# A change to a kernel

A Trainium2 kernel in Tile for eight cores. Each change is traced through the code before it is run; then its result is given, and at the end why.

## The reference

~~~python
import jax, jax.numpy as jnp
from jax import lax
import numpy as np
D_MODEL = 1024
BATCH = 1
SEQ = 1024
DEPTH = 1
CHUNK = 64
MIX_WIDTH = D_MODEL
CONV_WIDTH = MIX_WIDTH // 2
RET_WIDTH = MIX_WIDTH - CONV_WIDTH
RET_HEADS = 4
RET_HEAD_DIM = RET_WIDTH // RET_HEADS
CONV_KERNEL = 31
D_FF = 4 * D_MODEL
ROPE_BASE = 10000.0
EPS = 1e-6
IN_WIDTH = 2 * CONV_WIDTH + 4 * RET_WIDTH
kernel_name = "hybrid_conv_retention_encoder"
def rms_norm(x, g):
    xf = x.astype(jnp.float32)
    y = xf * lax.rsqrt(jnp.mean(xf * xf, axis=-1, keepdims=True) + EPS)
    return (y * g.astype(jnp.float32)).astype(x.dtype)
def layer_norm(x, g, b):
    xf = x.astype(jnp.float32)
    mu = jnp.mean(xf, axis=-1, keepdims=True)
    var = jnp.mean(jnp.square(xf - mu), axis=-1, keepdims=True)
    y = (xf - mu) * lax.rsqrt(var + EPS)
    return (y * g.astype(jnp.float32) + b.astype(jnp.float32)).astype(x.dtype)
def conv_group(u, w_dw, b_dw, ln_g, ln_b):
    a, gate = jnp.split(u, 2, axis=-1)
    h = a * jax.nn.sigmoid(gate)
    h = lax.conv_general_dilated(
        h, w_dw[:, None, :], window_strides=(1,),
        padding=[(CONV_KERNEL - 1, 0)],
        dimension_numbers=("NWC", "WIO", "NWC"),
        feature_group_count=CONV_WIDTH) + b_dw
    h = layer_norm(h, ln_g, ln_b)
    return jax.nn.silu(h)
def rotary(x, cos, sin):
    x1, x2 = jnp.split(x, 2, axis=-1)
    c = cos[None, :, None, :]
    s = sin[None, :, None, :]
    return jnp.concatenate([x1 * c - x2 * s, x1 * s + x2 * c], axis=-1)
def chunk_retention(q, k, v):
    b, s, h, d = q.shape
    n = s // CHUNK
    dt = q.dtype
    q = q.reshape(b, n, CHUNK, h, d)
    k = k.reshape(b, n, CHUNK, h, d)
    v = v.reshape(b, n, CHUNK, h, d)
    log_gamma = jnp.log(1.0 - jnp.exp2(-5.0 - jnp.arange(h, dtype=jnp.float32)))
    idx = jnp.arange(CHUNK, dtype=jnp.float32)
    dist = jnp.abs(idx[:, None] - idx[None, :])
    d_intra = jnp.exp(log_gamma[:, None, None] * dist[None]).astype(dt)
    w_key = jnp.exp(log_gamma[:, None] * (CHUNK - 1 - idx)[None]).astype(dt)
    w_qry = jnp.exp(log_gamma[:, None] * (idx + 1.0)[None]).astype(dt)
    g_chunk = jnp.exp(log_gamma * CHUNK).astype(dt)[None, :, None, None]
    scores = jnp.einsum("bnihd,bnjhd->bnhij", q, k) * d_intra
    o_intra = jnp.einsum("bnhij,bnjhe->bnihe", scores, v)
    kv = jnp.einsum("bnjhd,hj,bnjhe->nbhde", k, w_key, v)
    def step(state, kv_c):
        return state * g_chunk + kv_c, state
    _, s_prev = lax.scan(step, jnp.zeros((b, h, d, d), dt), kv)
    o_inter = jnp.einsum("bnihd,hi,nbhde->bnihe", q, w_qry, s_prev)
    return (o_intra + o_inter).reshape(b, s, h, d)
def retention_group(q, k, v, g, norm_g, cos, sin):
    b, s, _ = q.shape
    q = rotary(q.reshape(b, s, RET_HEADS, RET_HEAD_DIM), cos, sin)
    k = rotary(k.reshape(b, s, RET_HEADS, RET_HEAD_DIM), cos, sin) * (RET_HEAD_DIM ** -0.5)
    v = v.reshape(b, s, RET_HEADS, RET_HEAD_DIM)
    o = chunk_retention(q, k, v)
    o = rms_norm(o, norm_g.reshape(RET_HEADS, RET_HEAD_DIM))
    return o.reshape(b, s, RET_WIDTH) * jax.nn.silu(g)
def setup_float32(seed: int = 0) -> dict:
    key = jax.random.key(0)
    ks = jax.random.split(key, 16)
    f32 = jnp.float32
    nrm = lambda k, shape, scale: jax.random.normal(k, shape, f32) * scale
    return {
        "x": nrm(ks[0], (BATCH, SEQ, D_MODEL), 1.0),
        "norm1_g": 1.0 + nrm(ks[1], (DEPTH, D_MODEL), 0.02),
        "w_in": nrm(ks[2], (DEPTH, D_MODEL, IN_WIDTH), D_MODEL ** -0.5),
        "conv_w": nrm(ks[3], (DEPTH, CONV_KERNEL, CONV_WIDTH), CONV_KERNEL ** -0.5),
        "conv_b": nrm(ks[4], (DEPTH, CONV_WIDTH), 0.02),
        "conv_ln_g": 1.0 + nrm(ks[5], (DEPTH, CONV_WIDTH), 0.02),
        "conv_ln_b": nrm(ks[6], (DEPTH, CONV_WIDTH), 0.02),
        "ret_norm_g": 1.0 + nrm(ks[7], (DEPTH, RET_WIDTH), 0.02),
        "w_out": nrm(ks[8], (DEPTH, MIX_WIDTH, D_MODEL), MIX_WIDTH ** -0.5),
        "norm2_g": 1.0 + nrm(ks[9], (DEPTH, D_MODEL), 0.02),
        "w_ff1": nrm(ks[10], (DEPTH, D_MODEL, D_FF), D_MODEL ** -0.5),
        "w_ff2": nrm(ks[11], (DEPTH, D_FF, D_MODEL), D_FF ** -0.5),
        "final_g": 1.0 + nrm(ks[12], (D_MODEL,), 0.02),
    }
def reference_float32(x, norm1_g, w_in, conv_w, conv_b, conv_ln_g, conv_ln_b, ret_norm_g,
              w_out, norm2_g, w_ff1, w_ff2, final_g):
    s = x.shape[1]
    pos = jnp.arange(s, dtype=jnp.float32)
    inv_freq = ROPE_BASE ** (-jnp.arange(0, RET_HEAD_DIM, 2, dtype=jnp.float32) / RET_HEAD_DIM)
    ang = pos[:, None] * inv_freq[None, :]
    cos = jnp.cos(ang).astype(x.dtype)
    sin = jnp.sin(ang).astype(x.dtype)
    split_at = [2 * CONV_WIDTH + i * RET_WIDTH for i in range(4)]
    for l in range(DEPTH):
        h = rms_norm(x, norm1_g[l])
        u = h @ w_in[l]
        u_conv, q, k, v, g = jnp.split(u, split_at, axis=-1)
        a_out = conv_group(u_conv, conv_w[l], conv_b[l], conv_ln_g[l], conv_ln_b[l])
        b_out = retention_group(q, k, v, g, ret_norm_g[l], cos, sin)
        x = x + jnp.concatenate([a_out, b_out], axis=-1) @ w_out[l]
        h = rms_norm(x, norm2_g[l])
        x = x + jnp.square(jax.nn.relu(h @ w_ff1[l])) @ w_ff2[l]
    return rms_norm(x, final_g)
_first_inputs = setup_float32
def setup_float32(seed=0):
    import zlib
    import numpy as np
    out = dict(_first_inputs(seed))
    spreads = {}
    factors = {'norm1_g': 2.859,
     'conv_b': 15.958,
     'conv_ln_g': 46.488,
     'conv_ln_b': 52.475,
     'ret_norm_g': 20.415,
     'norm2_g': 10.484,
     'final_g': 8.263}
    for name, (base, spread) in spreads.items():
        noise = np.random.default_rng([zlib.crc32(name.encode()), seed]).standard_normal(out[name].shape)
        drawn = base * np.exp(spread * noise) if base else spread * noise
        out[name] = __import__('jax').numpy.asarray(drawn.astype(out[name].dtype))
    for name, factor in factors.items():
        out[name] = (out[name] * factor).astype(out[name].dtype)
    return out
_narrow_inputs = setup_float32
def setup_float32(seed=0):
    out = dict(_narrow_inputs(seed))
    wider = {'conv_ln_g': 4.18, 'conv_ln_b': 3.82, 'ret_norm_g': 3.73, 'final_g': 3.23}
    for name, times in wider.items():
        mean = out[name].mean()
        out[name] = (mean + times * (out[name] - mean)).astype(out[name].dtype)
    return out
_drawn_inputs = setup_float32
def setup_float32(seed=0):
    import zlib
    import numpy as np
    out = dict(_drawn_inputs(seed))
    spreads = {}
    factors = {}
    for name, (base, spread) in spreads.items():
        noise = np.random.default_rng([zlib.crc32(name.encode()), seed]).standard_normal(out[name].shape)
        drawn = base * np.exp(spread * noise) if base else spread * noise
        out[name] = __import__('jax').numpy.asarray(drawn.astype(out[name].dtype))
    for name, factor in factors.items():
        out[name] = (out[name] * factor).astype(out[name].dtype)
    return out
def setup_inputs():
    return {k: jnp.asarray(v).astype(jnp.bfloat16) for k, v in setup_float32(0).items()}
def reference(**inputs):
    out = reference_float32(**{k: v.astype(jnp.float32) for k, v in inputs.items()})
    return jax.tree.map(lambda v: v.astype(jnp.bfloat16), out)
~~~

## The kernel

This version passes the check below. Parts that the changes do not touch are left out, as marked.

~~~python
import numpy as np
import ml_dtypes
import concourse.bass as bass
from concourse import mybir
from concourse.libnrt import (
    get_dma_mask_from_physical,
    logical_to_physical_core_id,
    PhysicalAddress,
)
BF = mybir.dt.bfloat16
F32 = mybir.dt.float32
ALU = mybir.AluOpType
ACTF = mybir.ActivationFunctionType
ENG = mybir.EngineType
EPS = 1e-6
S, D, H, HD = 1024, 1024, 4, 128
NT = 31
P = 128
FF_LOC = 2048
# ... lines 20 to 26 left out
def _tables():
    pos = np.arange(S, dtype=np.float64)
    inv = 10000.0 ** (-np.arange(0, HD, 2, dtype=np.float64) / HD)
    ang = pos[:, None] * inv[None, :]
    lg = np.log(1.0 - np.exp2(-5.0 - np.arange(H, dtype=np.float64)))
    gq = np.exp(lg[None, :] * (pos[:, None] - 512.0))
    gk = np.exp(-lg[None, :] * (pos[:, None] - 512.0)) * HD ** -0.5
    j = np.arange(P)[:, None]
    i = np.arange(P)[None, :]
    ta = np.zeros((8, P, TA))
    tb = np.zeros((8, P, TB))
    for r in range(8):
        par = r % 2
        blocks = (r, r ^ 1)
        heads = (2 * par, 2 * par + 1)
        cs, sn = [], []
        for gt in (gk, gq):
            for b in blocks:
                rows = slice(b * P, (b + 1) * P)
                for h in heads:
                    cs.append(np.cos(ang[rows]) * gt[rows, h : h + 1])
                    sn.append(np.sin(ang[rows]) * gt[rows, h : h + 1])
        dm = []
        for h in heads:
            same = (j // 64) == (i // 64)
            dm.append(np.where(i >= j, 1.0, np.where(same, np.exp(2.0 * lg[h] * (j - i)), 0.0)))
        tb[r] = np.concatenate(cs + sn + dm, axis=1)
        mask = np.zeros((P, 16))
        for s in range(8):
            mask[:, s] = float(s % 2 == par and s // 2 < r // 2)
        mask[0:32, 8] = float(blocks[0] > 0)
        mask[32:64, 8] = float(blocks[1] > 0)
        mask[:, 9] = par
        mask[:, 10] = 1 - par
        own = [2 * par, 2 * par + 1, 2 - 2 * par, 3 - 2 * par]
        order = list(range(8)) + [8 + g * 4 + o for g in range(3) for o in own]
        perm = np.zeros((P, 24))
        for c, o in enumerate(order):
            perm[o, c] = 1.0
        sel = np.zeros((P, 62))
        for a in range(2):
            for t in range(NT):
                sel[t * 4 + 2 * par + a, a * NT + t] = 0.5
        ta[r] = np.concatenate([np.eye(P), np.tile(np.eye(64), (2, 1)), mask, perm, sel], axis=1)
    f = ml_dtypes.bfloat16
    return ta.reshape(8 * P, TA).astype(f), tb.reshape(8 * P, TB).astype(f)
def _peer(arm, rank):
    base = arm.logical - arm.logical % 8
    phys = logical_to_physical_core_id(base + rank, arm.node_id_4, trn_type="TRN2")
    pa = PhysicalAddress.from_phys(phys % 128, node_id=arm.node_id_4)
    mask = get_dma_mask_from_physical(arm.pa.phys, pa.phys)
    return pa, mask
def kernel(tc, ins, outs):
    nc = tc.nc
    out = outs[0]
    V, A, G, T = nc.vector, nc.scalar, nc.gpsimd, nc.tensor
    MUL, ADD, SUB = ALU.mult, ALU.add, ALU.subtract
    groups = [list(range(8))]
    ta_np, tb_np = _tables()
    taba = nc.inline_tensor(ta_np, name="taba")
    tabb = nc.inline_tensor(tb_np, name="tabb")
    pid = nc.partition_id()
    par = pid % 2
    npar = (pid + 1) % 2
    row0 = pid * P
    prow0 = (pid // 2) * 256 + npar * P
    halo0 = ((pid + 7) % 8) * P + 96
    phalo0 = (((pid // 2) * 2 + npar + 7) % 8) * P + 96
    x = ins["x"]
    w_in = ins["w_in"][0]
    def gate(ins_, *after):
        for a in after:
            tc.add_manual_dep(
                ins_.ins,
                a.ins.name,
                mybir.DependencyInfo(mybir.DependencyClass.Sync, mybir.DependencyReason.DATA),
                reason="load after",
            )
    from contextlib import ExitStack
    with ExitStack() as es:
        es.enter_context(nc.allow_low_precision("bf16 matmul operands"))
# ... lines 108 to 120 stand in the diff
        crecv = S_([P, 256], "crecv")
        rrecv = S_([P, 2, P], "rrecv")
        hpar = S_([P, 8, P], "hpar")
        fpar = S_([P, D], "fpar")
        gat = S_([P, 8, D], "gat")
        es.enter_context(
            tc.manual_schedule(engines={ENG.PE, ENG.Activation, ENG.DVE, ENG.SP, ENG.Pool})
        )
        ca = S_([P, TA], "ca")
        cb = S_([P, TB], "cb")
        xo = S_([P, 2, D], "xo")
        xh = S_([64, D], "xh")
        n1r = S_([8, P], "n1r")
        prow = S_([20, P], "prow")
        cbr = S_([1, 256], "cbr")
        cwr = S_([124, P], "cwr")
        wkv = wp.tile([P, 8, 2, 256], BF, name="wkv", tag="wkv")
        wq = wp.tile([P, 8, 256], BF, name="wq")
        wg = wp.tile([P, 8, 256], BF, name="wg")
        wag = wp.tile([P, 8, 2, 256], BF, name="wag", tag="wag")
        wo = wp.tile([P, 8, D], BF, name="wo")
        w1 = wp.tile([P, 8, FF_LOC], BF, name="w1")
        w2 = wp.tile([P, 16, D], BF, name="w2")
        ld = nc.sync.dma_start
        ld(out=xo[:, 0], in_=x[0, bass.ds(row0, P), :])
        nc.scalar.dma_start(out=ca[:], in_=taba[bass.ds(row0, P), :])
        nc.scalar.dma_start(out=n1r[:], in_=ins["norm1_g"].rearrange("o (a c) -> (o a) c", c=P))
        ld(out=xo[:, 1], in_=x[0, bass.ds(prow0, P), :])
        wkv_src = w_in[:, 1536:2560].rearrange("(k p) (t c) -> p k t c", p=P, c=512)
        def wkv_load(hf):
            for t in range(2):
                ld(out=wkv[:, 4 * hf : 4 * hf + 4, t], in_=wkv_src[:, 4 * hf : 4 * hf + 4, t, bass.ds(par * 256, 256)])
        wkv_load(0)
        ld(out=cwr[:], in_=ins["conv_w"].rearrange("o t (a c) -> (o t a) c", c=P))
        wkv_load(1)
        ld(out=xh[0:32], in_=x[0, bass.ds(halo0, 32), :])
        ld(out=xh[32:64], in_=x[0, bass.ds(phalo0, 32), :])
        ld(out=cb[:], in_=tabb[bass.ds(row0, P), :])
        ld(out=wq[:], in_=w_in[:, 1024:1536].rearrange("(k p) c -> p k c", p=P)[:, :, bass.ds(par * 256, 256)])
        wag_src = w_in[:, 0:1024].rearrange("(k p) (t c) -> p k t c", p=P, c=512)
        for t in (1, 0):
            ld(out=wag[:, :, t], in_=wag_src[:, :, t, bass.ds(par * 256, 256)])
        ld(out=wg[:], in_=w_in[:, 2560:3072].rearrange("(k p) c -> p k c", p=P)[:, :, bass.ds(par * 256, 256)])
        for k, (nm, n) in enumerate([("norm2_g", 8), ("conv_ln_g", 4), ("conv_ln_b", 4), ("ret_norm_g", 4)]):
            o = [0, 8, 12, 16][k]
            ld(out=prow[o : o + n, :], in_=ins[nm].rearrange("o (a c) -> (o a) c", c=P))
        ld(out=cbr[:], in_=ins["conv_b"][:, bass.ds(par * 256, 256)])
        cosT = cb[:, 0:512].rearrange("p (h c) -> p h c", c=64)
        sinT = cb[:, 512:1024].rearrange("p (h c) -> p h c", c=64)
        dm = cb[:, 1024:1280].rearrange("p (h c) -> p h c", c=P)
        ident = ca[:, 0:128]
        r64 = ca[:, 128:192]
        msk = ca[:, 192:208]
        perm = ca[0:20, 208:228]
        selw = ca[0:124, 232:294]
        warm = S_([P, 1], "warm", F32)
        V.memset(warm[:], 0.0)
        A.activation(warm[:], warm[:], ACTF.Silu)
        zer = S_([P, 512], "zer")
        V.memset(zer[:], 0.0)
        onesf = S_([P, P], "onesf", F32)
        V.memset(onesf[:], 1.0)
        ones1 = S_([1, P], "ones1")
        V.memset(ones1[:], 1.0)
        mh = S_([P, 4], "mh", F32)
        V.memset(mh[:], -0.5)
        V.memset(gat[:, 0:4], 0.0)
        G.memset(gat[:, 4:8], 0.0)
        def rsq(dst, src, n=1):
            G.tensor_scalar(dst, src, EPS, None, ADD)
            G.tensor_tensor(dst, dst, mh[0 : dst.shape[0], 0:n], ALU.pow)
        def sumsq(junk, src, scale, acc):
            V.scalar_tensor_tensor(junk, src, scale, src, MUL, MUL, accum_out=acc)
        with tc.collective(
            replica_groups=groups,
            shared_outs=[sall[:], crecv[:], rrecv[:], hpar[:], fpar[:], gat[:]],
            sems=7,
        ) as cc:
            s_state, s_c, s_r, s_h, s_f, s_g0, s_g1 = cc.sems
            def to_peer(dst, src, sem):
                for arm in tc.SwitchCoreId(engines=[ENG.Pool], n=128):
                    pa, mask = _peer(arm, (arm.logical % 8) ^ 1)
                    cc.remote_dma(dst, src, remote_sem=sem, pid=pa.pnc, routing_id=pa.rid, dma_engine_mask=mask)
                    cc.wait_inc(sem, mask.bit_count(), acquire=[dst])
            pwm = bank("pwm")
            for _ in range(7):
                T.matmul(pwm[:], zer[:, 0:P], zer[:], start=True, stop=True)
            xg = S_([P, 8, 320], "xg")
            xg4 = xg[:].rearrange("p k (b c) -> p k b c", b=2)
            ss1 = S_([P, 2], "ss1", F32)
            r1 = S_([P, 2], "r1", F32)
            junk = S_([P, D], "junk")
            g1 = S_([P, 8], "g1", F32)
            tp1 = bank("tp1")
            tx = [tbank("tx0"), tbank("tx1")]
            for b in range(2):
                for k in range(8):
                    T.transpose(tx[b][:, k, :], xo[:, b, k * P : (k + 1) * P], ident)
                if b == 0:
                    T.matmul(tp1[:, 0:8], n1r[:], ident[0:8, 0:8], start=True, stop=True)
                    V.tensor_copy(g1[:], tp1[:, 0:8])
                A.activation(junk[:], xo[:, b], ACTF.Square, scale=1.0 / 32, accum_out=ss1[:, b : b + 1])
                for q in range(2):
                    ks = slice(4 * q, 4 * q + 4)
                    if b and q:
                        for k in range(4, 8):
                            A.activation(xg4[:, k, b, 32:160], tx[b][:, k, :], ACTF.Copy, scale=g1[:, k : k + 1])
                    else:
                        V.tensor_tensor(
                            xg4[:, ks, b, 32:160], tx[b][:, ks, :], g1[:, ks].unsqueeze(2).to_broadcast([P, 4, P]), MUL
                        )
            rsq(r1[:], ss1[:], 2)
            mskf = S_([P, 16], "mskf", F32)
            V.tensor_copy(mskf[:], msk)
            T.matmul(tp1[:, 64:126], cwr[:], selw, start=True, stop=True)
            wT = S_([P, 2, NT], "wT")
            V.tensor_copy(wT[:].rearrange("p a t -> p (a t)"), tp1[:, 64:126])
            w64 = S_([P, 2, NT, 64], "w64")
            def w64_build(ct):
                G.tensor_tensor(
                    w64[:, ct],
                    r64.unsqueeze(1).to_broadcast([P, NT, 64]),
                    wT[:, ct].unsqueeze(2).to_broadcast([P, NT, 64]),
                    MUL,
                )
            w64_build(0)
            kq = S_([P, 8, P], "kq")
            rot = S_([P, 8, P], "rot")
            tA = S_([P, 8, P], "tA")
            tB = S_([P, 8, P], "tB")
            vb = S_([P, 4, P], "vb")
            def rotary(sl):
                q4 = kq[:, sl].rearrange("p h (t c) -> p h t c", t=2)
                a4 = tA[:, sl].rearrange("p h (t c) -> p h t c", t=2)
                b4 = tB[:, sl].rearrange("p h (t c) -> p h t c", t=2)
                o4 = rot[:, sl].rearrange("p h (t c) -> p h t c", t=2)
                c3, s3 = cosT[:, sl], sinT[:, sl]
                V.tensor_tensor(a4, q4, c3.unsqueeze(2).to_broadcast([P, 4, 2, 64]), MUL)
                V.tensor_tensor(b4[:, :, 0, :], q4[:, :, 1, :], s3, MUL)
                V.tensor_tensor(b4[:, :, 1, :], q4[:, :, 0, :], s3, MUL)
                V.tensor_tensor(o4[:, :, 0, :], a4[:, :, 0, :], b4[:, :, 0, :], SUB)
                V.tensor_tensor(o4[:, :, 1, :], a4[:, :, 1, :], b4[:, :, 1, :], ADD)
            def flat(ap):
                return ap.rearrange("p a c -> p (a c)")
            for b in range(2):
                pkv = bank("pkv")
                for k in range(8):
                    T.matmul(
                        pkv[:],
                        xg[:, k, b * 160 + 32 : b * 160 + 160],
                        wkv[:, k].rearrange("p t c -> p (t c)"),
                        start=k == 0,
                        stop=k == 7,
                    )
                A.activation(flat(kq[:, 2 * b : 2 * b + 2]), pkv[:, 0:256], ACTF.Copy, scale=r1[:, b : b + 1])
                V.tensor_scalar(flat(vb[:, 2 * b : 2 * b + 2]), pkv[:, 256:512], r1[:, b : b + 1], None, MUL)
            rotary(slice(0, 4))
            th = tbank("th")
            for k in range(8):
                T.transpose(th[:, k, 0:64], xh[:, k * P : (k + 1) * P], ident[0:64, 0:64])
            V.tensor_tensor(
                xg4[:, :, :, 0:32],
                th[:, :, 0:64].rearrange("p k (b c) -> p k b c", b=2),
                g1[:].unsqueeze(2).unsqueeze(3).to_broadcast([P, 8, 2, 32]),
                MUL,
            )
            ssh = S_([64, 1], "ssh", F32)
            A.activation(junk[0:64, :], xh[:], ACTF.Square, scale=1.0 / 32, accum_out=ssh[:])
            rh = S_([64, 1], "rh", F32)
            rsq(rh[:], ssh[:])
            G.tensor_tensor(rh[:], rh[:], mskf[0:64, 8:9], MUL)
            w64_build(1)
            dg = S_([P, 2, P], "dg", F32)
            dgh = S_([64, 64], "dgh", F32)
# ... lines 295 to 313 stand in the diff
                for b in range(2):
                    T.matmul(
                        pT[:, h * P : (h + 1) * P], rot[:, 2 * b + h, :], vb[:, 2 * b + h, :], start=b == 0, stop=b == 1
                    )
            for c in range(4):
                T.matmul(pS[:, c * P : (c + 1) * P], rot[:, c, :], vb[:, c, :], start=True, stop=True)
            st_mine = S_([P, 256], "st_mine")
            A.activation(st_mine[:], pT[:, 0:256], ACTF.Copy)
            inc_s = cc.remote_dma_broadcast_einops(
                sall[:], st_mine[:], remote_sem=s_state, repeat="R p f -> S p R f"
            )
            trig_s = cc.last_trigger
            cc.wait_inc(s_state, inc_s, acquire=[sall[:]])
            for a, base in ((2, 512), (3, 512), (0, 0), (1, 0)):
                off = (par if a % 2 == 0 else npar) * 256 + base
                d = ld(
                    out=wo[:, 2 * a : 2 * a + 2, :],
                    in_=ins["w_out"][0][bass.ds(off, 256), :].rearrange("(k p) c -> p k c", p=P),
                )
                gate(d, trig_s)
            w1s = ins["w_ff1"][0].rearrange("(k p) c -> p k c", p=P)
            w2s = ins["w_ff2"][0].rearrange("(k p) c -> p k c", p=P)
            for f in range(2):
                ld(out=w1[:, :, f * 512 : (f + 1) * 512], in_=w1s[:, :, f * 512 : (f + 1) * 512])
            mI = S_([P, 8, P], "mI")
            G.tensor_tensor(
                mI[:], ident.unsqueeze(1).to_broadcast([P, 8, P]), msk[:, 0:8].unsqueeze(2).to_broadcast([P, 8, P]), MUL
            )
            rotary(slice(4, 8))
# ... lines 343 to 360 stand in the diff
                    T.matmul(pr3[:, :, 32:160], onesf[:], dg[:], start=True, stop=True)
                    T.matmul(
# ... lines 363 to 382 stand in the diff
                psc[:].rearrange("p (b h c) -> p b (h c)", b=2, c=P),
# ... lines 384 to 540 stand in the diff
                gate(d, x2_i)
            ld(out=fg[:], in_=ins["final_g"][:].unsqueeze(0).to_broadcast([P, D]))
            ss2 = S_([P, 1], "ss2", F32)
            r2 = S_([P, 1], "r2", F32)
# ... lines 545 to 566 stand in the diff
            for b, q in ((1, 0), (1, 1), (0, 2), (1, 2), (0, 3), (1, 3)):
                ff1(b, q)
            fsend = S_([P, D], "fsend", tag="mI")
            for n in range(2):
                pp = bank("pp")
                for f in range(16):
                    T.matmul(pp[:], hid[:, 1, f, :], w2[:, f, n * 512 : (n + 1) * 512], start=f == 0, stop=f == 15)
                A.activation(fsend[:, n * 512 : (n + 1) * 512], pp[:], ACTF.Copy)
            to_peer(fpar[:], fsend[:], s_f)
            yp = wp.tile([P, 2, D], F32, name="yp", tag="wag")
            y, pre = yp[:, 0], yp[:, 1]
            ss3 = S_([P, 3], "ss3", F32)
            e3 = S_([P, 1], "e3", F32)
            V.scalar_tensor_tensor(pre, fpar[:], r2[:], x2[:], MUL, ADD)
            for c, (n0, nn) in enumerate(((0, 512), (512, 256), (768, 256))):
                ns = slice(n0, n0 + nn)
                pp = bank("pp")
                for f in range(16):
                    T.matmul(pp[:, 0:nn], hid[:, 0, f, :], w2[:, f, ns], start=f == 0, stop=f == 15)
                V.scalar_tensor_tensor(y[:, ns], pp[:, 0:nn], r2[:], pre[:, ns], MUL, ADD)
                A.activation(junk[:, ns], y[:, ns], ACTF.Square, scale=1.0 / 32, accum_out=ss3[:, c : c + 1])
                V.tensor_tensor(y[:, ns], y[:, ns], fg[:, ns], MUL)
                if c == 1:
                    V.scalar_tensor_tensor(e3[:], ss3[:, 0:1], EPS, ss3[:, 1:2], ADD, ADD)
            r3 = S_([P, 1], "r3", F32)
            G.tensor_tensor(r3[:], ss3[:, 2:3], e3[:], ADD)
            G.tensor_tensor(r3[:], r3[:], mh[:, 0:1], ALU.pow)
            fin = [S_([P, 512], f"fin{n}", tag=("zer", "sm")[n]) for n in range(2)]
            V.tensor_scalar(fin[0][:], y[:, 0:512], r3[:], None, MUL)
            A.activation(fin[1][:], y[:, 512:1024], ACTF.Copy, scale=r3[:])
            for arm in tc.SwitchCoreId(engines=[ENG.Pool], n=128):
                r = arm.logical % 8
                pa, mask = _peer(arm, 0)
                tot = 0
                if r == 0:
                    base = arm.logical - arm.logical % 8
                    for o in range(8):
                        srcp = logical_to_physical_core_id(base + o, arm.node_id_4, trn_type="TRN2")
                        tot += get_dma_mask_from_physical(srcp % 128, arm.pa.phys).bit_count()
                for n in range(2):
                    cc.remote_dma(
                        gat[:, r, n * 512 : (n + 1) * 512],
                        fin[n][:],
                        remote_sem=(s_g0, s_g1)[n],
                        pid=pa.pnc,
                        routing_id=pa.rid,
                        dma_engine_mask=mask,
                    )
                if r == 0:
                    for n in range(2):
                        cc.wait_inc((s_g0, s_g1)[n], tot, acquire=[gat[:, :, n * 512 : (n + 1) * 512]])
            for n in range(2):
                ld(
                    out=out[0].rearrange("(r p) c -> p r c", p=P)[:, :, n * 512 : (n + 1) * 512],
                    in_=gat[:, :, n * 512 : (n + 1) * 512],
                )
~~~

## The check

Each version is built for the chip and then run in the instruction-level simulator with its race detector on. The run must end, and the outputs must be finite and agree with the reference within bounds. A version can fail by a data race, a semaphore race, a deadlock, NaN or inf, wrong values, a read of memory that it has not written, or a refusal by the build. The simulator fills memory that was never written with NaN and refuses most reads of bytes that still belong to an earlier tile. Tile gives a tile its slot at its first write; tiles of one tag take their slots in the order in which the code first writes them, while other ready work may be reordered; a deadlock over slots is found when the kernel is built. The race detector takes semaphore waits and drains, with what follows from them, as order. Queue order serves between TensorE's matmuls and transposes, except in the row-tile case below; on another engine it does not order a compute instruction's write after an earlier compute instruction's read, whatever the distance. It also counts as data races, when nothing orders them, two engines on one PSUM bank and 32-partition quadrant, reads included; two matmuls from different row tiles of one tiling mode into one bank and quadrant; and two Pool instructions in which different Q7 cores both read or both write the same 16 partitions, the cores being counted from each operand's start partition. A wait on an engine's compute instruction covers its earlier compute instructions. Most reads of SBUF or PSUM bytes last written under another tensor's name are refused, padding included.

## Change 1, to the kernel above

~~~diff
--- before.py
+++ after.py
@@ -108,13 +108,11 @@
         wp = es.enter_context(tc.tile_pool(name="wp", bufs=1))
         sp = es.enter_context(tc.tile_pool(name="sp", bufs=1))
         rp = es.enter_context(tc.tile_pool(name="rp", bufs=2))
-        pm = es.enter_context(tc.tile_pool(name="pm", bufs=4, space=bass.MemoryType.PSUM))
-        pt = es.enter_context(tc.tile_pool(name="pt", bufs=2, space=bass.MemoryType.PSUM))
-        pc = es.enter_context(tc.tile_pool(name="pc", bufs=1, space=bass.MemoryType.PSUM))
+        pm = es.enter_context(tc.tile_pool(name="pm", bufs=8, space=bass.MemoryType.PSUM))
         def bank(name):
             return pm.tile([P, 512], F32, name=name, tag="mm")
         def tbank(name):
-            return pt.tile([P, 8, P], BF, name=name, tag="tp")
+            return pm.tile([P, 8, P], BF, name=name, tag="mm")
         def S_(shape, name, dt=BF, tag=None):
             return sp.tile(shape, dt, name=name, tag=tag or name)
         sall = S_([P, 8, 256], "sall")
@@ -295,19 +293,13 @@
             for b in range(2):
                 V.tensor_scalar(dg[:, b], ident, r1[:, b : b + 1], None, MUL)
             V.tensor_scalar(dgh[:], ident[0:64, 0:64], rh[:], None, MUL)
-            pq = bank("pq")
+            pq = [bank("pq0"), bank("pq1")]
             for b in range(2):
                 for k in range(8):
                     T.matmul(
-                        pq[:, b * 256 : b * 256 + 256],
-                        xg[:, k, b * 160 + 32 : b * 160 + 160],
-                        wq[:, k, :],
-                        start=k == 0,
-                        stop=k == 7,
-                    )
-                A.activation(
-                    flat(kq[:, 4 + 2 * b : 6 + 2 * b]), pq[:, b * 256 : b * 256 + 256], ACTF.Copy, scale=r1[:, b : b + 1]
-                )
+                        pq[b][:, 0:256], xg[:, k, b * 160 + 32 : b * 160 + 160], wq[:, k, :], start=k == 0, stop=k == 7
+                    )
+                A.activation(flat(kq[:, 4 + 2 * b : 6 + 2 * b]), pq[b][:, 0:256], ACTF.Copy, scale=r1[:, b : b + 1])
             pS = bank("pS")
             pT = bank("pT")
             for h in range(2):
@@ -343,18 +335,17 @@
             sS = S_([P, 512], "sS")
             A.activation(sS[:], pS[:], ACTF.Copy)
             hT = S_([P, 2, 320], "hT")
-            pcv = [pc.tile([P, 2, 256], F32, name=f"pcv{i}") for i in range(2)]
-            tqk = tbank("tqk")
-            qkT = S_([P, 8, P], "qkT")
             rbc = S_([P, 320], "rbc", F32)
-            def inproj(ps, ct, half):
+            def inproj(ct, half):
+                ps = bank("pag")
                 for k in range(8):
                     T.matmul(
                         ps[:, 0:320], wag[:, k, half, ct * P : (ct + 1) * P], xg[:, k, :], start=k == 0, stop=k == 7
                     )
+                return ps
+            qkT = S_([P, 8, P], "qkT")
             for ct in range(2):
-                pag = [bank("pga"), bank("pgb")]
-                inproj(pag[1], ct, 1)
+                pgt = inproj(ct, 1)
                 if ct == 0:
                     pr = bank("pr")
                     pr3 = pr[:, 0:320].rearrange("p (b c) -> p b c", b=2)
@@ -363,20 +354,28 @@
                         pr3[:, :, 0:32], onesf[0:64, :], dgh[:].rearrange("p (b c) -> p b c", b=2), start=True, stop=True
                     )
                     A.activation(rbc[:], pr[:, 0:320], ACTF.Copy)
-                inproj(pag[0], ct, 0)
+                    tqk = tbank("tqk")
+                    for h in range(8):
+                        T.transpose(tqk[:, h, :], rot[:, h, :], ident)
+                pa_ = inproj(ct, 0)
                 gg = rp.tile([P, 320], BF, name="gg")
                 aa = rp.tile([P, 320], BF, name="aa")
                 tg = rp.tile([P, 320], BF, name="tg")
-                V.tensor_tensor(gg[:], pag[1][:, 0:320], rbc[:], MUL)
+                V.tensor_tensor(gg[:], pgt[:, 0:320], rbc[:], MUL)
                 A.activation(tg[:], gg[:], ACTF.Tanh, scale=0.5)
-                V.tensor_tensor(aa[:], pag[0][:, 0:320], rbc[:], MUL)
+                V.tensor_tensor(aa[:], pa_[:, 0:320], rbc[:], MUL)
                 V.scalar_tensor_tensor(hT[:, ct, :], tg[:], 1.0, aa[:], ADD, MUL)
-            for h in range(8):
-                T.transpose(tqk[:, h, :], rot[:, h, :], ident)
-            A.activation(flat(qkT[:]), flat(tqk[:]), ACTF.Copy)
+                if ct == 0:
+                    A.activation(flat(qkT[:]), flat(tqk[:]), ACTF.Copy)
+            pst0 = bank("pst0")
+            for r in range(8):
+                T.matmul(pst0[:, 0:256], mI[:, r, :], sall[:, r, :], start=r == 0, stop=r == 7)
             psc = bank("psc")
             for c in range(4):
                 T.matmul(psc[:, c * P : (c + 1) * P], qkT[:, c, :], qkT[:, 4 + c, :], start=True, stop=True)
+            tpar = bank("tpar")
+            T.matmul(tpar[:, 0:20], prow[:], perm, start=True, stop=True)
+            st0 = S_([P, 2, 256], "st0")
             sm = S_([P, 4, P], "sm")
             V.tensor_tensor(
                 sm[:].rearrange("p (b h) c -> p b (h c)", b=2),
@@ -384,157 +383,171 @@
                 flat(dm).unsqueeze(1).to_broadcast([P, 2, 256]),
                 MUL,
             )
-            tpar = bank("tpar")
-            T.matmul(tpar[:, 0:20], prow[:], perm, start=True, stop=True)
+            for b in range(2):
+                V.scalar_tensor_tensor(
+                    st0[:, b], sS[:, 256 - b * 256 : 512 - b * 256], mskf[:, 9 + b : 10 + b], pst0[:, 0:256], MUL, ADD
+                )
             parc = S_([P, 20], "parc", F32)
             V.tensor_copy(parc[:], tpar[:, 0:20])
             g2, lng, lnb, rg = (parc[:, a:b] for a, b in ((0, 8), (8, 12), (12, 16), (16, 20)))
+            cpar = S_([P, 2, 2, 256], "cpar")
+            csend = S_([P, 256], "csend")
+            bst = S_([P, 3, 6], "bst", F32)
+            mv = S_([P, 2], "mv", F32)
             def taps(ct):
+                pcv = [bank("pcv"), bank("pcv")]
                 h3 = hT[:, ct].rearrange("p (b c) -> p b c", b=2)
                 for t in range(NT):
                     for i in range(2):
                         jj = t % 2
-                        last = T.matmul(
-                            pcv[i][64 * jj : 64 * jj + 64, ct, :],
+                        T.matmul(
+                            pcv[i][64 * jj : 64 * jj + 64, 0:256],
                             w64[64 * i : 64 * i + 64, ct, t, :],
                             h3[64 * i : 64 * i + 64, :, 2 + t : 2 + t + P],
                             start=t < 2,
                             stop=t >= NT - 2,
                             skip_group_check=True,
                         )
-                return last
-            pg = bank("pg")
-            gs = S_([P, 4, P], "gs")
-            for b in range(2):
-                for k in range(8):
-                    T.matmul(
-                        pg[:, b * 256 : b * 256 + 256],
-                        xg[:, k, b * 160 + 32 : b * 160 + 160],
-                        wg[:, k, :],
-                        start=k == 0,
-                        stop=k == 7,
-                    )
-                A.activation(
-                    flat(gs[:, 2 * b : 2 * b + 2]), pg[:, b * 256 : b * 256 + 256], ACTF.Silu, scale=r1[:, b : b + 1]
-                )
-            pst0 = bank("pst0")
-            for r in range(8):
-                T.matmul(pst0[:, 0:256], mI[:, r, :], sall[:, r, :], start=r == 0, stop=r == 7)
-            st0 = S_([P, 2, 256], "st0")
-            for b in range(2):
-                V.scalar_tensor_tensor(
-                    st0[:, b], sS[:, 256 - b * 256 : 512 - b * 256], mskf[:, 9 + b : 10 + b], pst0[:, 0:256], MUL, ADD
-                )
+                A.activation(cpar[:, ct, 0], pcv[0][:, 0:256], ACTF.Copy)
+                V.tensor_copy(cpar[:, ct, 1], pcv[1][:, 0:256])
+            def conv_rows(ct):
+                pcs = bank("pcs")
+                T.matmul(
+                    pcs[:, 0:256].rearrange("p (b c) -> p b c", b=2),
+                    ones1[:],
+                    cbr[:, ct * P : (ct + 1) * P].unsqueeze(1).to_broadcast([1, 2, P]),
+                    start=True,
+                    stop=False,
+                    skip_group_check=True,
+                )
+                for b in (1, 0):
+                    for i in range(2):
+                        o = b * P + i * 64
+                        T.matmul(
+                            pcs[:, o : o + 64],
+                            cpar[:, ct, i, b * P : b * P + P],
+                            r64,
+                            start=False,
+                            stop=True,
+                            skip_group_check=True,
+                        )
+                c_i = A.activation(csend[:, ct * P : (ct + 1) * P], pcs[:, P : 2 * P], ACTF.Copy)
+                V.bn_stats(bst[:, ct], pcs[:, 0:P])
+                return pcs, c_i
+            taps(0)
             po = bank("po")
             for c in (2, 3, 0, 1):
-                hs = slice(c * P, (c + 1) * P)
-                T.matmul(po[:, hs], sm[:, c, :], vb[:, c, :], start=True, stop=False)
-                T.matmul(po[:, hs], qkT[:, 4 + c, :], st0[:, c // 2, (c % 2) * P : (c % 2 + 1) * P], start=False, stop=True)
+                T.matmul(po[:, c * P : (c + 1) * P], sm[:, c, :], vb[:, c, :], start=True, stop=False)
+                T.matmul(
+                    po[:, c * P : (c + 1) * P],
+                    qkT[:, 4 + c, :],
+                    st0[:, c // 2, (c % 2) * P : (c % 2 + 1) * P],
+                    start=False,
+                    stop=True,
+                )
             sso = S_([P, 4], "sso", F32)
             for c in range(4):
                 pc_ = po[:, c * P : (c + 1) * P]
                 A.activation(junk[:, 0:P], pc_, ACTF.Square, scale=HD ** -0.5, accum_out=sso[:, c : c + 1])
             ro = S_([P, 4], "ro", F32)
             rsq(ro[:], sso[:], 4)
-            taps(0)
+            pcs0, _ = conv_rows(0)
             taps(1)
+            gs = S_([P, 4, P], "gs")
             yr = S_([P, 4, P], "yr")
-            for c in (2, 3, 0, 1):
-                V.scalar_tensor_tensor(yr[:, c, :], po[:, c * P : (c + 1) * P], ro[:, c : c + 1], gs[:, c, :], MUL, MUL)
-            ty = tbank("ty")
-            for c in (2, 3, 0, 1):
-                T.transpose(ty[:, c, :], yr[:, c, :], ident)
+            ty = [tbank("ty0"), tbank("ty1")]
             rsend = S_([P, 2, P], "rsend")
             rown = S_([P, 2, P], "rown")
-            V.tensor_tensor(rsend[:], ty[:, 2:4, :], rg[:, 0:2].unsqueeze(2).to_broadcast([P, 2, P]), MUL)
+            def grows(b):
+                pg = bank("pg")
+                for k in range(8):
+                    T.matmul(
+                        pg[:, 0:256], xg[:, k, b * 160 + 32 : b * 160 + 160], wg[:, k, :], start=k == 0, stop=k == 7
+                    )
+                return pg
+            def gated(b, pg):
+                A.activation(flat(gs[:, 2 * b : 2 * b + 2]), pg[:, 0:256], ACTF.Silu, scale=r1[:, b : b + 1])
+                for c in (2 * b, 2 * b + 1):
+                    V.scalar_tensor_tensor(
+                        yr[:, c, :], po[:, c * P : (c + 1) * P], ro[:, c : c + 1], gs[:, c, :], MUL, MUL
+                    )
+            def ret_cols(b, dst):
+                for h in range(2):
+                    T.transpose(ty[b][:, h, :], yr[:, 2 * b + h, :], ident)
+                V.tensor_tensor(dst[:], ty[b][:, 0:2, :], rg[:, 0:2].unsqueeze(2).to_broadcast([P, 2, P]), MUL)
+            pg1 = grows(1)
+            pcs1, cs_i = conv_rows(1)
+            to_peer(crecv[:], csend[:], s_c)
+            gated(1, pg1)
+            pg0 = grows(0)
+            ret_cols(1, rsend)
             to_peer(rrecv[:], rsend[:], s_r)
-            V.tensor_tensor(rown[:], ty[:, 0:2, :], rg[:, 0:2].unsqueeze(2).to_broadcast([P, 2, P]), MUL)
-            pcs = bank("pcs")
-            T.matmul(
-                pcs[:].rearrange("p (b c) -> p b c", b=2),
-                ones1[:],
-                cbr[:].unsqueeze(1).to_broadcast([1, 2, 256]),
-                start=True,
-                stop=False,
-                skip_group_check=True,
-            )
-            cpar = S_([P, 2, 512], "cpar")
-            A.activation(cpar[:, 0, :], pcv[0][:].rearrange("p a c -> p (a c)"), ACTF.Copy)
-            V.tensor_copy(cpar[:, 1, :], pcv[1][:].rearrange("p a c -> p (a c)"))
-            for b in (1, 0):
-                for ct in range(2):
-                    for i in range(2):
-                        o = b * 256 + ct * P + i * 64
-                        T.matmul(
-                            pcs[:, o : o + 64],
-                            cpar[:, i, ct * 256 + b * P : ct * 256 + b * P + P],
-                            r64,
-                            start=False,
-                            stop=True,
-                            skip_group_check=True,
-                        )
-            csend = S_([P, 256], "csend")
-            cs_i = A.activation(csend[:], pcs[:, 256:512], ACTF.Copy)
-            to_peer(crecv[:], csend[:], s_c)
             for f in range(2, 4):
                 d = ld(out=w1[:, :, f * 512 : (f + 1) * 512], in_=w1s[:, :, f * 512 : (f + 1) * 512])
                 gate(d, cs_i)
-            bst = S_([P, 2, 6], "bst", F32)
-            mv = S_([P, 2], "mv", F32)
-            V.bn_stats(bst[:, 0], pcs[:, 0:256])
             pw = [bank("pw0"), bank("pw1")]
-            def wout(src, kk, start, stop):
-                for n in range(2):
+            def wout(n, src, kk, stop=False):
+                for c in range(4):
                     for a in range(len(kk)):
                         T.matmul(
-                            pw[n][:],
+                            pw[n][:, c * P : (c + 1) * P],
+                            wo[:, kk[a], (4 * n + c) * P : (4 * n + c + 1) * P],
                             src[:, a, :],
-                            wo[:, kk[a], n * 512 : (n + 1) * 512],
-                            start=start and a == 0,
+                            start=False,
                             stop=stop and a == len(kk) - 1,
+                            skip_group_check=True,
                         )
-            wout(rown, (4, 5), True, False)
-            wout(rrecv, (6, 7), False, False)
-            V.bn_stats(bst[:, 1], crecv[:])
+            for n in range(2):
+                for c in range(4):
+                    T.matmul(
+                        pw[n][:, c * P : (c + 1) * P],
+                        xo[:, 0, (4 * n + c) * P : (4 * n + c + 1) * P],
+                        ident,
+                        start=c == 0,
+                        stop=False,
+                        skip_group_check=True,
+                    )
+            V.bn_stats(bst[:, 2], crecv[:])
             V.bn_aggr(mv[:], bst[:].rearrange("p a c -> p (a c)"))
             lrs = S_([P, 1], "lrs", F32)
             rsq(lrs[:], mv[:, 1:2])
+            gated(0, pg0)
+            ret_cols(0, rown)
+            for n in range(2):
+                wout(n, rown, (4, 5))
             zc = S_([P, 4, P], "zc")
-            V.tensor_scalar(flat(zc[:, 0:2]), pcs[:, 0:256], mv[:, 0:1], lrs[:], SUB, MUL)
+            V.tensor_scalar(zc[:, 0, :], pcs0[:, 0:P], mv[:, 0:1], lrs[:], SUB, MUL)
+            V.tensor_scalar(zc[:, 1, :], pcs1[:, 0:P], mv[:, 0:1], lrs[:], SUB, MUL)
             V.tensor_scalar(flat(zc[:, 2:4]), crecv[:], mv[:, 0:1], lrs[:], SUB, MUL)
-            tz = tbank("tz")
+            tz = [tbank("tz0"), tbank("tz1")]
             yTc = S_([P, 4, P], "yTc")
+            wout(0, rrecv, (6, 7))
             for ct in range(4):
-                T.transpose(tz[:, ct, :], zc[:, ct, :], ident)
-            for ct in range(4):
+                T.transpose(tz[ct // 2][:, ct % 2, :], zc[:, ct, :], ident)
                 A.activation(
-                    yTc[:, ct, :], tz[:, ct, :], ACTF.Silu, scale=lng[:, ct : ct + 1], bias=lnb[:, ct : ct + 1]
-                )
-            wout(yTc, (0, 1), False, False)
-            wout(yTc[:, 2:4], (2, 3), False, True)
-            x2b = S_([P, D], "x2b", tag="tA")
-            x2 = S_([P, D], "x2", F32)
-            th2 = tbank("th2")
+                    yTc[:, ct, :], tz[ct // 2][:, ct % 2, :], ACTF.Silu, scale=lng[:, ct : ct + 1], bias=lnb[:, ct : ct + 1]
+                )
+            wout(1, rrecv, (6, 7))
+            wout(0, yTc, (0, 1))
+            wout(0, yTc[:, 2:4], (2, 3), True)
+            wout(1, yTc, (0, 1, 2, 3), True)
             hT2 = S_([P, 8, P], "hT2")
-            for n in range(2):
-                ns = slice(n * 512, (n + 1) * 512)
-                V.tensor_tensor(x2b[:, ns], pw[n][:], xo[:, 0, ns], ADD)
-                for k in range(4 * n, 4 * n + 4):
-                    T.transpose(th2[:, k, :], x2b[:, k * P : (k + 1) * P], ident)
-            for n in range(2):
-                nv = 4 if n == 0 else 2
+            x2T = S_([P, 8, P], "x2T", tag="tA")
+            x2 = S_([P, D], "x2")
+            def gain2(n, c0, c1):
                 V.tensor_tensor(
-                    hT2[:, 4 * n : 4 * n + nv, :],
-                    th2[:, 4 * n : 4 * n + nv, :],
-                    g2[:, 4 * n : 4 * n + nv].unsqueeze(2).to_broadcast([P, nv, P]),
+                    hT2[:, 4 * n + c0 : 4 * n + c1, :],
+                    pw[n][:, c0 * P : c1 * P].rearrange("p (c r) -> p c r", r=P),
+                    g2[:, 4 * n + c0 : 4 * n + c1].unsqueeze(2).to_broadcast([P, c1 - c0, P]),
                     MUL,
                 )
-            for k in (6, 7):
-                A.activation(hT2[:, k, :], th2[:, k, :], ACTF.Copy, scale=g2[:, k : k + 1])
+            gain2(0, 0, 4)
+            gain2(1, 0, 2)
+            for c in (2, 3):
+                A.activation(hT2[:, 4 + c, :], pw[1][:, c * P : (c + 1) * P], ACTF.Copy, scale=g2[:, 4 + c : 5 + c])
             to_peer(hpar[:], hT2[:], s_h)
-            for n in range(2):
-                ns = slice(n * 512, (n + 1) * 512)
-                x2_i = V.tensor_tensor(x2[:, ns], pw[n][:], xo[:, 0, ns], ADD)
+            A.activation(flat(x2T[:, 0:4]), pw[0][:], ACTF.Copy)
+            x2_i = V.tensor_copy(flat(x2T[:, 4:8]), pw[1][:])
             fg = S_([P, D], "fg")
             for f in range(4):
                 d = ld(out=w2[:, 4 * f : 4 * f + 4], in_=w2s[:, 4 * f : 4 * f + 4])
@@ -545,22 +558,29 @@
             hid = wp.tile([P, 2, 16, P], BF, name="hid", tag="wkv")
             hidv = hid[:].rearrange("p b f c -> p f b c")
             src = (hT2, hpar)
-            def ff1(b, q):
+            def ff1(b, q, parts=1):
                 pf = bank("pf")
-                for f in range(4 * q, 4 * q + 4):
-                    for k in range(8):
-                        T.matmul(
-                            pf[:, (f % 4) * P : (f % 4 + 1) * P],
-                            w1[:, k, f * P : (f + 1) * P],
-                            src[b][:, k, :],
-                            start=k == 0,
-                            stop=k == 7,
-                        )
+                n = 8 // parts
+                for k0 in range(0, 8, n):
+                    for f in range(4 * q, 4 * q + 4):
+                        for k in range(k0, k0 + n):
+                            T.matmul(
+                                pf[:, (f % 4) * P : (f % 4 + 1) * P],
+                                w1[:, k, f * P : (f + 1) * P],
+                                src[b][:, k, :],
+                                start=k == 0 and (parts == 1 or f % 4 == 0),
+                                stop=k == 7,
+                                skip_group_check=parts > 1,
+                            )
                 rl = rp.tile([P, 512], BF, name="rl")
                 A.activation(rl[:], pf[:], ACTF.Relu)
                 V.tensor_tensor(hid[:, b, 4 * q : 4 * q + 4, :].rearrange("p f c -> p (f c)"), rl[:], rl[:], MUL)
-            ff1(0, 0)
+            ff1(0, 0, 2)
             ff1(0, 1)
+            tx2 = tbank("tx2")
+            for k in range(8):
+                T.transpose(tx2[:, k, :], x2T[:, k, :], ident)
+            V.tensor_copy(x2[:], flat(tx2[:]))
             A.activation(junk[:], x2[:], ACTF.Square, scale=1.0 / 32, accum_out=ss2[:])
             V.tensor_scalar(r2[:], ss2[:], EPS, None, ADD)
             V.reciprocal(r2[:], r2[:])
~~~

### Trace

1. The diff, in order.
 - Pools: `pm`, `pt` and `pc` become one `pm` with `bufs=8`; `tbank` takes tag "mm".
 - `pq` becomes two tiles.
 - `inproj` allocates its own bank; `tqk` and `qkT` move into the `ct == 0` trip.
 - `pst0`, `st0` and `tpar` move up.
 - `taps` allocates `pcv` per `ct` and copies to `cpar`; new `conv_rows` per `ct`; `bst` has three groups.
 - The gate branch is split into `grows`, `gated` and `ret_cols`; the `crecv` exchange precedes `rrecv`.
 - `wout` produces the transposed result, with x added by an identity matmul; `x2T` on tag "tA"; `x2` becomes bf16.
 - `ff1` gains `parts`; `tx2` transposes `x2T` back.

2. Pool space. `[P, 512]` F32 is 2048 bytes per partition, and `[P, 8, P]` BF is also 2048. Eight slots use 16 KiB, all of PSUM, and every tile has its own bank. Every printed use of `pt` and `pc` is gone. SBUF shrinks: `x2` loses 2 KiB, and `bst` grows by 24 bytes.

3. Can slots deadlock? Every first write of an "mm" tile is on TensorE, in code order: pwm, tx0, tp1, tx1, pkv, pkv, th, pq0, then pq1 as the ninth. By then pwm (PE only), tx0 and tx1 can be freed without later PE work. Next come pT, pS, pag, pr, tqk, pag, pag, pag, pst0, psc, tpar. Their readers on ACT and DVE need no PE work beyond the next tile's matmuls (the first `pgt` needs `pr`'s through `rbc`, and `pst0` needs `psc`'s, since DVE reads `psc` first); for example, `tqk` is read after `tg`, which needs `pgt` and `rbc`.

4. The late part, by count of tiles that need later PE work. At the second `taps`: `po`, `pcs0` and two pcv, four. At `pg0`: `po`, `pcs0`, `pcs1`, `pg0`, with pg1 freed by `gated(1)`. At `pw1`: `po`, `pcs0`, `pcs1`, `pg0`, `pw0`, `pw1`, six, plus ty[1], which `ret_cols(1, rsend)` frees. `ty[0]` makes seven or eight, and ty[1] is freed without it. For tz0 and tz1, `po`, `pg0` and ty[0] are gone. Slots taken from a free pool never need a ninth. A strict rotation would pair `pw1` with `pcs0`, but slots are given at first write from whatever is free, so that pairing is not forced.

5. Pool queue. `to_peer(crecv...)` sends and then waits on `s_c`; both peers send before waiting, and the send needs only the two `conv_rows` calls. Next `rsend` goes out, and its producers (`ro`, `gs`, ty[1]) need no later Pool work, since `rsq(ro...)` was issued earlier. `lrs` follows the `s_r` wait, and of the received tiles `mv` needs only `crecv`. No cycle between the cores; each semaphore keeps its single use.

6. Does `taps` break row-tile rules? For t=0, i=0 writes `pcv[0][0:64]` and i=1 writes `pcv[1][0:64]`: different row tiles, different banks. t=1 writes partitions 64 to 127 with `start=t < 2`, so quadrants 2 and 3 are cleared separately. At t=30, jj=0, and the read columns end at 2+30+128 = 160, the block's width. A reused slot was drained by an ACT or DVE reader before release; the only unread tile, pwm, is full-height work. Closed.

7. `conv_rows`. The bias matmul covers columns 0:256 with start=True. The four accumulations at o = 128, 192, 0, 64 then add onto set bits. `cpar[:, ct, i, b*P:...]` holds both jj halves in 128 partitions, and `r64` sums them. `csend[:, ct*P:...]` gets b=1, the same channel order as before, and `bst[:, ct]` gets b=0. ACT and DVE both read `pcs`, within one tensor, so Tile orders them.

8. Do three `bn_stats` groups of 128, 128 and 256 columns average wrongly? Each group is six values, which leaves room for a count in each half; an aggregation that uses counts weights them properly. The Trainium skill does not say what the six values are. All 18 values are written before `bn_aggr`. This remains a modest doubt, not a shown fault.

9. `wout`. For each n, the identity matmul has `start=c == 0`: c=0 clears the whole bank's bits, and c=1..3 find them clear and overwrite. The PSUM page of the Trainium skill states this idiom: first_mm only on the first matmul of the bank, with disjoint columns. Then rown, rrecv and yTc accumulate with start=False. Result: `wo[:, kk, block].T @ src[:, a, :]` is [feature, row], and `xo` block transposed is also [feature, row]. Every kk 0..7 occurs once per n: n=0 as (4,5),(6,7),(0,1),(2,3), n=1 with `(0, 1, 2, 3)` in one call over a=0..3. Readers come after the last matmul.

10. `gain2(0, 0, 4)` and `gain2(1, 0, 2)` cover k=0..5, and ACT covers 6 and 7. Per-feature gain now lies on partitions in both cases, matching `g2[:, k]`. The DVE instructions take one PSUM input each. In `po`, `yr` and `zc` likewise only one tensor comes from PSUM; `lrs` and `mv` are scalars.

11. `x2T` on tag "tA": `tA` was last read in `rotary(slice(4, 8))`, on DVE. Both halves of `x2T` are written, by ACT and DVE, before the `tx2` transposes. `tx2[:, k, :]` is [row, feature], all eight blocks written, then copied flat to `x2`. bf16 to bf16 transposes keep the dtype. Rounding `x2` to bf16 costs about 2^-9 relative; norm2_g near 10.5 under a square makes the feed-forward term far larger, so the error is small in the output.

12. `ff1(0, 0, 2)`: k0=0 runs f=0..3 with k=0..3, start only at f=0, k=0; later f overwrite on cleared bits. k0=4 adds k=4..7. With parts=1 the old flags return. Correct.

13. Retention moves. `tqk` reads `rot` after both `rotary` calls. `pst0` reads `sall`, acquired by the `s_state` wait, and `mI`, built before. `rsend` uses yr 2 and 3, `rown` 0 and 1, with the same `rg[:, 0:2]`. `tz[ct // 2]` alternates PE writes with ACT reads in one bank, ordered by Tile within the tensor.

14. Weighing: no race, slot cycle or unwritten read appears. The riskiest new access is `pw1`'s first write beside `po`, `pcs0`, `pcs1` and `pg0`; the eight slots of `bufs=8` close it. The remaining doubts are the uneven statistics groups and bf16 `x2`. The forecast is a pass.

Verdict before the run: it passes the check (chance of passing: 82 in 100).

### Result

The version passed the check.

## Why change 1 passed

A near version gave wrong values:

~~~text
AssertionError: relative error 2.255005e-01 > 2e-2
assert 0.22550047057550524 < 0.02
~~~

From that version to this one:

~~~diff
--- before.py
+++ after.py
@@ -504,5 +504,5 @@
                         xo[:, 0, (4 * n + c) * P : (4 * n + c + 1) * P],
                         ident,
-                        start=True,
+                        start=c == 0,
                         stop=False,
                         skip_group_check=True,
@@ -569,5 +569,5 @@
                                 w1[:, k, f * P : (f + 1) * P],
                                 src[b][:, k, :],
-                                start=k == 0,
+                                start=k == 0 and (parts == 1 or f % 4 == 0),
                                 stop=k == 7,
                                 skip_group_check=parts > 1,
~~~

The two easiest places to break are the shared-bank accumulations: `pw[n]`, where four column groups of 128 are open at once, and `pf` in `ff1(0, 0, 2)`, where four are opened in the first half of k and finished in the second. The deciding rule is on the PSUM page of the Trainium skill: a first matmul clears the written-bits, not the data, of the whole 2 KiB bank on the quadrants it writes, and a matmul without the flag overwrites where the bit is clear.

`start=c == 0` clears `pw[n]` once; the identity matmuls for c=1..3 find clear bits and overwrite, and all later `wout` matmuls add. `start=k == 0 and (parts == 1 or f % 4 == 0)` does the same for `pf`.

The near version restarts each group. In `pw[n]`, c=3 clears the bits of c=0..2, so their next `wout` matmul overwrites x: six of eight 128-feature blocks lose the residual. In `pf`, f=0..2 lose k=0..3, because k=4 overwrites. Its finite `relative error 2.255005e-01 > 2e-2` fits this; the message does not split the two losses. With `parts` 1, restarting is harmless, as each group finishes before the next starts.

On a chip. No chip run of this version is shown, and a pass in the simulator leaves that open.

The trace in hindsight. Steps 9 and 12 decided it: both flag patterns were traced to the right rule.

Step 5 is false: "sends and then waits on `s_c`" and "`lrs` follows the `s_r` wait". `cc.wait_inc` holds no engine by default; this core's later accesses to `crecv` or `rrecv` wait. `lrs` needs `mv`, hence `crecv`.

Step 4 overcounts. At `pw1` its "six" includes `po` and `pg0`, whose last reads in `gated(0)` need no later PE work; four remain: `pcs0`, `pcs1`, `pw0`, `pw1`. "`ty[0]` makes seven or eight" is five or six, since those transposes follow `gated(0)`.

Step 14 names `pw1`'s slot as the riskiest access; the near version failed at the start flags.

Step 8 guessed at the statistics layout. The pass does not show that layout; it shows only that the uneven groups and bf16 `x2` stay within the check's bounds.

To carry over. When several column groups of one PSUM bank stay open together, as when a loop over k is split or a residual is added first, check that only the first matmul issued in that bank and quadrant carries the start flag.
